# A change to a kernel

A Trainium2 kernel in Tile. Each change is traced through the code before it is run; then its result is given, and at the end why.

## The inputs

From the reference program:

~~~python
D_MODEL = 2048
BATCH = 1
SEQ = 256
DEPTH = 2
HEAD_DIM = 128
SGU_GROUPS = 8
SGU_CHUNK = 128
SGU_WIDTH = SGU_GROUPS * HEAD_DIM
NSA_HEADS = 8
NSA_KV_GROUPS = 2
NSA_REP = NSA_HEADS // NSA_KV_GROUPS
NSA_WIDTH = NSA_HEADS * HEAD_DIM
KV_WIDTH = NSA_KV_GROUPS * HEAD_DIM
CMP_LEN = 32
CMP_STRIDE = 16
SLC_LEN = 64
SLC_TOP_N = 16
WINDOW = 512
Q_BLOCK = 128
N_BRANCH = 3
FORCE_SCORE = 1e9
EVEN_IN_WIDTH = 2 * SGU_WIDTH + NSA_WIDTH + 6 * KV_WIDTH + N_BRANCH * NSA_HEADS
EVEN_MIX_WIDTH = SGU_WIDTH + NSA_WIDTH
CONV_WIDTH = D_MODEL
CONV_K = 3
D_FF = -(-8 * D_MODEL // (3 * 256)) * 256
N_EVEN = (DEPTH + 1) // 2
N_ODD = DEPTH // 2
EPS = 1e-6
NEG = -1e30
kernel_name = 'hybrid_sgu_nsa_shortconv_trunk'
_drawn_inputs = setup_inputs
def setup_inputs(seed: int = 0) -> dict:
    key = jax.random.key(seed)
    ks = jax.random.split(key, 24)
    nrm = lambda k, shape, fan_in: jax.random.normal(k, shape, jnp.float32) * fan_in ** -0.5
    gain = lambda k, shape: 1.0 + 0.1 * jax.random.normal(k, shape, jnp.float32)
    return {
        'x': jax.random.normal(ks[0], (BATCH, SEQ, D_MODEL), jnp.float32),
        'norm_mix': gain(ks[1], (DEPTH, D_MODEL)),
        'norm_ffn': gain(ks[2], (DEPTH, D_MODEL)),
        'norm_f': gain(ks[3], (D_MODEL,)),
        'w_in_ab': nrm(ks[4], (N_EVEN, D_MODEL, EVEN_IN_WIDTH), D_MODEL),
        'w_out_ab': nrm(ks[5], (N_EVEN, EVEN_MIX_WIDTH, D_MODEL), EVEN_MIX_WIDTH),
        'sgu_w': nrm(ks[6], (N_EVEN, SGU_GROUPS, SGU_CHUNK, SGU_CHUNK), SGU_CHUNK),
        'sgu_b': gain(ks[7], (N_EVEN, SGU_GROUPS, SGU_CHUNK)),
        'sgu_g': gain(ks[8], (N_EVEN, SGU_GROUPS, HEAD_DIM)),
        'cmp_pe_k': 0.1 * jax.random.normal(ks[9], (N_EVEN, CMP_LEN, HEAD_DIM), jnp.float32),
        'cmp_w1_k': nrm(ks[10], (N_EVEN, CMP_LEN, HEAD_DIM, HEAD_DIM), CMP_LEN * HEAD_DIM),
        'cmp_w2_k': nrm(ks[11], (N_EVEN, HEAD_DIM, HEAD_DIM), HEAD_DIM),
        'cmp_pe_v': 0.1 * jax.random.normal(ks[12], (N_EVEN, CMP_LEN, HEAD_DIM), jnp.float32),
        'cmp_w1_v': nrm(ks[13], (N_EVEN, CMP_LEN, HEAD_DIM, HEAD_DIM), CMP_LEN * HEAD_DIM),
        'cmp_w2_v': nrm(ks[14], (N_EVEN, HEAD_DIM, HEAD_DIM), HEAD_DIM),
        'w_in_c': nrm(ks[15], (N_ODD, D_MODEL, 3 * CONV_WIDTH), D_MODEL),
        'conv_w': nrm(ks[16], (N_ODD, CONV_K, CONV_WIDTH), CONV_K),
        'w_out_c': nrm(ks[17], (N_ODD, CONV_WIDTH, D_MODEL), CONV_WIDTH),
        'w_gate': nrm(ks[18], (DEPTH, D_MODEL, D_FF), D_MODEL),
        'w_up': nrm(ks[19], (DEPTH, D_MODEL, D_FF), D_MODEL),
        'w_down': nrm(ks[20], (DEPTH, D_FF, D_MODEL), D_FF),
    }
def setup_inputs(seed=0):
    import zlib
    import numpy as np
    out = dict(_drawn_inputs(seed))
    spreads = {}
    factors = {'cmp_pe_k': 8.0}
    for name, (base, spread) in spreads.items():
        noise = np.random.default_rng([zlib.crc32(name.encode()), seed]).standard_normal(out[name].shape)
        drawn = base * np.exp(spread * noise) if base else spread * noise
        out[name] = __import__('jax').numpy.asarray(drawn.astype(out[name].dtype))
    for name, factor in factors.items():
        out[name] = (out[name] * factor).astype(out[name].dtype)
    return out
~~~

## The kernel

This version passes the check below. Parts that the changes do not touch are left out, as marked.

~~~python
from contextlib import ExitStack
import concourse.bass as bass
import concourse.tile as tile
from concourse import mybir
from concourse.masks import make_identity
from concourse._compat import with_exitstack
F32 = mybir.dt.float32
BF16 = mybir.dt.bfloat16
F32R = mybir.dt.float32r
AF = mybir.ActivationFunctionType
ALU = mybir.AluOpType
AX = mybir.AxisListType
P = 128
S = 256
MT = 2
D = 2048
KT = D // P
DFF = 5632
FKT = DFF // P
NW = 512
EPS = 1e-6
HEADS = 8
GELU_A = 0.7978845608028654
GELU_B = 0.044715
NEG = -1e30
RAWS = 6
MORE = 2
TS = 2
LATE_PAD = 32
AHEAD = 3
# ... lines 31 to 46 stand in the diff
        self.ring, self.slot = [(parts, i) for i in range(AHEAD + 1)], 0
        self.sums = None
        self.raw_plan, self.units = [], []
        self.raw, self.hl, self.home = {}, {}, {}
        self.loaded = self.split_to = 0
        self.free = [raws] * RAWS
        self.soon = {}
        self.hooks = {}
        self.at_unit = 0
        self.turn = 0
    def plan(self, ap):
        self.raw_plan.append(ap)
        return len(self.raw_plan) - 1
    def bank(self, key):
        return self.psum[key in FREE].tile([P, NW], F32, name="pm" if key in FREE else "pg")
    def widen(self, pool):
        self.ring.insert(self.slot, (pool, len(self.ring)))
        self.sums = pool
        self.free += [pool] * MORE
    def gemm(self, w, groups, n0, src, done, tail=0, between=None):
        chunk = {"ps": None, "done": done}
        for gi, g in enumerate(groups):
            k0, gk = g if isinstance(g, tuple) else (g, 4)
            for k in range(k0, k0 + gk, 2):
                ri = self.plan(w[k * P:(k + 2) * P, n0:n0 + NW].rearrange("(k p) n -> p k n", p=P))
                self.units.append({"raw": ri, "k0": k, "src": src, "chunk": chunk, "frees": 1, "first": gi == 0 and k == k0,
                                   "last": gi == len(groups) - 1 and k == k0 + gk - 2, "tail": 0})
            if between and gi < len(groups) - 1:
                ap, use = between.pop(0)
                self.units.append({"raw": self.plan(ap), "use": use, "frees": 1})
        if tail:
            self.units[-tail]["tail"] = tail
    def block(self, ws, form, src, begun, summed, done):
        order, pattern = form
        first = len(self.units)
        chunk = {"banks": {}, "uses": {}}
        queue = {"n": [], "s": []}
        for kp, seven in order:
            k0 = 2 * kp
            wk = [w[(kb + k0) * P:(kb + k0 + 2) * P, n0:n0 + NW].rearrange("(k p) n -> p k n", p=P) for w, kb, n0 in ws]
            def t(k, m, k0=k0):
                return lambda: src.tile(k0 + k, m)
            def s(i, kp=kp):
                return lambda: src.sum(kp, i)
            if not seven:
                for n in range(2):
                    queue["n"].append((wk[n], {"frees": 1, "mms": [(k, t(k, m), BANK[n][m]) for m in range(MT)
                                                                    for k in range(2)]}))
            else:
                queue["s"].append((wk, t, s))
                queue["s"].extend([None] * 3)
        for c in pattern.replace(" ", ""):
            item = queue[c].pop(0)
            if c == "n":
# ... lines 101 to 124 left out
                chunk["uses"].setdefault(key, []).append((len(self.units), x))
            self.units.append(u)
        assert not queue["n"] and not queue["s"]
        self.on(last_sum, lambda: summed(0, chunk["banks"]))
        self.on(last_sum + 1, lambda: summed(1, chunk["banks"]))
        end = len(self.units)
        self.soon[end - 1] = lambda: done(0, chunk["banks"])
        self.soon[end] = lambda: done(1, chunk["banks"])
        for u, fn in begun:
            self.on(first + u, fn)
    def on(self, unit, fn, *args):
        self.hooks.setdefault(unit, []).append(lambda: fn(*args))
    def at(self, delay, fn):
        self.hooks.setdefault(self.at_unit + delay, []).append(fn)
    def load(self):
        while self.free and self.loaded < len(self.raw_plan):
            ap = self.raw_plan[self.loaded]
            pool = self.free.pop(0)
            t = pool.tile([P, 2 * NW], F32, name="raw", bufs=RAWS if pool is self.raws else MORE)
            v = t.rearrange("p (k n) -> p k n", n=NW)
            if isinstance(ap, tuple):
                (wa, wb), ts = ap
                ts.append(self.sums.tile([P, 3, NW], F32, name="ts", bufs=TS))
                self.nc.sync.dma_start(out=ts[0][:, 0], in_=wa[:, 0])
                self.nc.sync.dma_start(out=ts[0][:, 1], in_=wb[:, 1])
                for k in range(2):
                    self.nc.gpsimd.dma_start(out=ts[0][:, k], in_=wb[:, 0], accum_op=ALU.add)
                self.nc.sync.dma_start(out=v[:, 1], in_=wb[:, 1])
            else:
                self.nc.sync.dma_start(out=t.rearrange("p (k n) -> p k n", n=ap.shape[-1]), in_=ap)
            self.raw[self.loaded] = v
            self.home[self.loaded] = pool
            self.loaded += 1
    def split(self, pieces=None):
        i = self.split_to
        u = self.units[i]
        nc = self.nc
        if u.get("prep"):
            u["prep"]()
        w = u.get("w", 2)
        src = u["ts"][0][:, u["at"]:u["at"] + w] if "ts" in u else self.raw[u["raw"]]
        pool, k = self.ring[self.slot]
        self.slot = (self.slot + 1) % len(self.ring)
        hv = pool.tile([P, 2, NW], F32R, name=f"wh{k}")
        lv = pool.tile([P, 2, NW], F32R, name=f"wl{k}")
        for ks in pieces or (slice(0, w),):
            nc.scalar.activation(hv[:, ks], src[:, ks], AF.Copy)
            if "then" in u:
                u["then"]()
            nc.vector.tensor_sub(lv[:, ks], src[:, ks], hv[:, ks].bitcast(F32))
        self.hl[i] = (hv, lv)
        self.split_to += 1
        if "frees" in u:
            self.free.append(self.home[u["raw"]])
# ... lines 179 to 185 stand in the diff
        c = u["chunk"]
        if "mms" in u:
            for x, (j, op, key) in enumerate(u["mms"]):
                uses = c["uses"][key]
                if uses[0] == (i, x):
                    c["banks"][key] = self.bank(key)
                ps = c["banks"][key]
                xh, xl = op()
                nc.tensor.matmul(ps, xh, hv[:, j, :], start=uses[0] == (i, x), stop=False)
                nc.tensor.matmul(ps, xh, lv[:, j, :], start=False, stop=False)
# ... lines 196 to 202 stand in the diff
                nc.tensor.matmul(ps[m], xh, hv[:, k, :], start=u["first"] and k == 0, stop=False)
                nc.tensor.matmul(ps[m], xh, lv[:, k, :], start=False, stop=False)
                nc.tensor.matmul(ps[m], xl, hv[:, k, :], start=False, stop=u["last"] and k == 1)
    def ahead(self, i):
        while self.split_to < min(len(self.units), i + 1 + min(len(self.ring) - 1, 2 + i // 8)):
            self.split()
    def after(self, i):
        for fn in self.hooks.pop(i, []):
            fn()
    def run(self):
        n = len(self.units)
        i = 0
        while i < n:
            self.at_unit = i
            u = self.units[i]
            c = u.get("chunk")
            if c is None:
                u["use"](*self.hl[i])
                self.ahead(i)
                self.after(i)
                i += 1
                continue
            if u.get("first"):
                c["ps"] = [self.bank(k) for k in BANK[self.turn]]
                self.turn ^= 1
            if u.get("tail"):
                for j in range(i, i + u["tail"]):
                    while self.split_to <= j:
                        self.split()
                for m in range(MT):
                    for j in range(i, i + u["tail"]):
                        self.multiply(j, [m])
# ... lines 235 to 246 stand in the diff
            if u.get("last"):
                c["done"](c["ps"])
            self.after(i)
            i += 1
        while self.hooks:
            self.at_unit = min(self.hooks)
            for fn in self.hooks.pop(self.at_unit):
                fn()
@with_exitstack
def trunk(ctx: ExitStack, tc: tile.TileContext, x, norm_mix, norm_ffn, norm_f, w_in_ab, w_out_ab, sgu_w, sgu_b,
          sgu_g, cmp_pe_k, cmp_w1_k, cmp_w2_k, cmp_pe_v, cmp_w1_v, cmp_w2_v, w_in_c, conv_w, w_out_c, w_gate,
          w_up, w_down, out):
    nc = tc.nc
    ctx.enter_context(tc.manual_schedule())
    const = ctx.enter_context(tc.tile_pool(name="const", bufs=1))
    raws = ctx.enter_context(tc.tile_pool(name="raws", bufs=3))
    parts = ctx.enter_context(tc.tile_pool(name="parts", bufs=1))
    acts = ctx.enter_context(tc.tile_pool(name="acts", bufs=1))
    yp = ctx.enter_context(tc.tile_pool(name="yp", bufs=1))
    small = ctx.enter_context(tc.tile_pool(name="small", bufs=2))
    psg = ctx.enter_context(tc.tile_pool(name="psg", bufs=4, space=bass.MemoryType.PSUM))
    psm = ctx.enter_context(tc.tile_pool(name="psm", bufs=4, space=bass.MemoryType.PSUM))
    st = Stream(nc, raws, parts, (psg, psm))
    def bank():
        return st.bank(P1)
    h = acts.tile([P, MT, D], F32, name="h")
    a_h = acts.tile([P, KT, S], F32R, name="a_h")
    a_l = acts.tile([P, KT, S], F32R, name="a_l")
    row0 = const.tile([16, P], F32, name="row0")
    xt = x[0].rearrange("(m p) d -> p m d", p=P)
    def x_load(eng, c):
        eng.dma_start(out=h[:, :, c * S:(c + 1) * S], in_=xt[:, :, c * S:(c + 1) * S])
    ident = const.tile([P, P], F32, name="ident")
    make_identity(nc, ident)
    mhalf = const.tile([P, 8], F32, name="mhalf")
    nc.gpsimd.memset(mhalf, -0.5)
    def fold(n):
        t = const.tile([2 * n, n], F32, name=f"fold{n}")
        nc.gpsimd.memset(t, 0.0)
        for base in (0, -n):
            nc.gpsimd.affine_select(out=t, in_=t, compare_op=ALU.not_equal, fill=1.0, base=base, pattern=[[-1, n]],
                                    channel_multiplier=1)
        return t
    fold60, fold48 = fold(30), fold(24)
    gains = const.tile([P, 120], F32, name="gains")
    peT = const.tile([P, 64], F32, name="peT")
    g_mix = [gains[:, 0:16], gains[:, 16:32]]
    g_ffn = [gains[:, 32:48], gains[:, 48:64]]
    g_conv = [gains[:, 64 + 16 * j:80 + 16 * j] for j in range(3)]
    g_sgub = gains[:, 112:120]
    def rest_loads():
        t = tok.tile([P, MT, NW], F32, name="tk")
        rows, pes = t[:104, 0, :P], t[:64, 1, :P]
        rest.extend((rows, pes))
        nc.scalar.dma_start(out=rows[0:16], in_=norm_mix[1].rearrange("(k p) -> k p", p=P))
        nc.scalar.dma_start(out=rows[16:48], in_=norm_ffn.rearrange("l (k p) -> (l k) p", p=P))
        nc.scalar.dma_start(out=rows[48:96], in_=conv_w.rearrange("o j (k p) -> (o j k) p", p=P))
        nc.scalar.dma_start(out=rows[96:104], in_=sgu_b[0])
        nc.scalar.dma_start(out=pes[0:32], in_=cmp_pe_k[0])
        nc.scalar.dma_start(out=pes[32:64], in_=cmp_pe_v[0])
    rest = []
    def rest_T():
        rows, pes = rest
        t = bank()
        nc.tensor.transpose(t[:, :104], rows, ident[:104, :104])
        nc.tensor.transpose(t[:, 104:168], pes, ident[:64, :64])
        nc.vector.tensor_copy(gains[:, 16:], t[:, :104])
        nc.vector.tensor_copy(peT, t[:, 104:168])
    def transposed_bank(src, c):
        t = bank()
        for k in range(2):
            for m in range(MT):
                nc.tensor.transpose(t[:, k * S + m * P:k * S + (m + 1) * P], src[:, m, c + k * P:c + (k + 1) * P], ident)
        return t.rearrange("p (k s) -> p k s", s=S)
    def transposed(src, c0):
        return [transposed_bank(src, c0 + 2 * b * P) for b in range(2)]
    def split_T(banks, dst, kt0, gain):
        dh, dl = dst
        for b, t in enumerate(banks):
            k0 = kt0 + 2 * b
            if gain is None:
                nc.scalar.activation(dh[:, k0:k0 + 2, :], t, AF.Copy)
                nc.vector.tensor_sub(dl[:, k0:k0 + 2, :], t, dh[:, k0:k0 + 2, :].bitcast(F32))
            else:
                gs = [gain[:, k0 + k:k0 + k + 1] for k in range(2)]
                for k, g in enumerate(gs):
                    nc.scalar.activation(dh[:, k0 + k, :], t[:, k, :], AF.Copy, scale=g)
                for k, g in enumerate(gs):
                    nc.vector.scalar_tensor_tensor(dl[:, k0 + k, :], t[:, k, :], g, dh[:, k0 + k, :].bitcast(F32),
                                                   op0=ALU.mult, op1=ALU.subtract)
    def square_sum(src, into):
        j = small.tile([P, NW], BF16, name="junk", bufs=1)
        nc.scalar.activation(j, src, AF.Square, accum_out=into)
    def rsqrt_mean(ss, n, width, name, r=None):
        v = small.tile([P, width], F32, name="v_" + name)
        nc.vector.tensor_scalar(v, ss, 1.0 / n, EPS, op0=ALU.mult, op1=ALU.add)
        if r is None:
            r = const.tile([P, width], F32, name="r_" + name)
        nc.gpsimd.tensor_tensor(r, v, mhalf[:, :width], op=ALU.pow)
        return r
    def row_scale(ssp, name, r=None):
        ss = small.tile([P, MT], F32, name="ss")
        nc.vector.tensor_reduce(ss, ssp, axis=AX.X, op=ALU.add)
        return rsqrt_mean(ss, D, MT, name, r)
    R = {}
# ... lines 352 to 358 stand in the diff
        a = xs[:, :4]
        if gain is not None:
            for k in range(2):
                nc.scalar.activation(a[:, 2 * k:2 * k + 2], src[:, 2 * k:2 * k + 2], AF.Copy,
                                     scale=gain[:, 2 * kp + k:2 * kp + k + 1])
        elif src.space == bass.MemoryType.PSUM:
            nc.scalar.activation(a, src, AF.Copy)
        else:
            a = src
        v = a.rearrange("p (k m) c -> p k (m c)", k=2)
        nc.vector.tensor_sub(xs[:, 4:6], a[:, 0:2], a[:, 1:4:2])
# ... lines 370 to 380 stand in the diff
        st.at(1, lambda: x_split(t, dst, kp, gain))
    def open_late():
        next_region()
        pool = late["pool"] = region("late")
        pool.tile([P, LATE_PAD], F32, name="pad")
# ... lines 386 to 397 stand in the diff
            late["g"], late["u"] = g, u
            nc.scalar.activation(g[:, 0], b[P1], AF.Copy)
            return
        g, u = late["g"], late["u"]
        nc.vector.tensor_sub(u[:, 0], b[P6], g[:, 0])
        nc.vector.tensor_sub(g[:, 1], b[P7], u[:, 0])
        nc.vector.tensor_sub(u[:, 1], b[P5], g[:, 1])
        nc.vector.tensor_add(u[:, 0], b[P5], u[:, 0])
    R = {}
    def norm_from(name, gain):
        ssp = const.tile([P, MT, 4], F32, name="ssp_" + name)
        def squares(c, m):
            square_sum(h[:, m, c * NW:(c + 1) * NW], ssp[:, m, c:c + 1])
        def pair(kp):
            x_pair(h, kp * S, src_a, kp, gain)
        def scale():
            R[name] = row_scale(ssp, name)
        return squares, pair, scale
    def add_to_h(n2, squares=None):
        c0 = 2 * n2 * NW
        def sums(part, b):
            summed(part, b)
            if part:
                for n, t in enumerate((late["g"], late["u"])):
                    hs = h[:, :, c0 + n * NW:c0 + (n + 1) * NW]
                    nc.vector.tensor_add(hs, hs, t)
        def done(n, b):
            for m in range(MT):
                hs = h[:, m, c0 + n * NW:c0 + (n + 1) * NW]
                nc.vector.tensor_add(hs, b[BANK[n][m]], hs)
            if squares:
                st.at(1, lambda: [squares(2 * n2 + n, m) for m in range(MT)])
        return sums, done
    stage = ExitStack()
    def region(name, bufs=1):
        return stage.enter_context(tc.tile_pool(name=name, bufs=bufs, reuse_waits="tile"))
    def next_region():
        stage.close()
    mix = region("mix")
    tok = region("tok", 2)
    att = region("att", 2)
    xv = region("xv", 2)
    ssx = const.tile([P, MT, 4], F32, name="ssp_x")
    r0, r0q, r0h = (const.tile([P, MT], F32, name=n) for n in ("r_x", "r0q", "r0h"))
    def x_squares(c, m):
        square_sum(h[:, m, c * NW:(c + 1) * NW], ssx[:, m, c:c + 1])
    def x_scale():
        row_scale(ssx, "x", r0)
        nc.vector.tensor_scalar_mul(r0q, r0, float(P) ** -0.5)
        nc.vector.tensor_scalar_mul(r0h, r0, 0.5)
    def x_tiles(b):
        split_T([transposed_bank(h, b * S)], (a_h, a_l), 2 * b, g_mix[0])
    NC = 15
    dist, cbias, cmask = [], [], []
# ... lines 452 to 483 left out
    src_a, src_x = Operand(a_h, a_l), Operand()
# ... lines 485 to 487 left out
    def to_tok(ps, scale, width=NW):
        t = tok.tile([P, MT, NW], F32, name="tk")
        for m in range(MT):
            nc.scalar.activation(t[:, m, :width], ps[m][:, :width], AF.Copy, scale=scale[:, m:m + 1])
        return t
    xc, hid = {}, {}
    def done_cmp(ps):
        x_scale()
        t = []
        def later(i):
# ... lines 498 to 505 left out
            nc.scalar.activation(xc[i][:, :, 0], w, AF.Copy)
# ... lines 507 to 525 left out
    def cmp_gelu(i, hv):
        t = bank()[:, :2 * NC]
        nc.tensor.matmul(t, hv, fold60, start=True, stop=True)
        v = small.tile([P, 2 * NC], F32, name="hw")
        nc.vector.tensor_copy(v, t)
        q = small.tile([P, 2 * NC], F32, name="hq")
# ... lines 532 to 567 left out
    def done_kv(br):
        def done(ps):
            t = tok.tile([P, MT, NW], F32, name="tk")
            kv[br] = mix.tile([P, MT, S], F32, name=f"kv{br}")
            for m in range(MT):
                nc.scalar.activation(t[:, m, :S], ps[m][:, :S], AF.Copy, scale=r0[:, m:m + 1])
                nc.scalar.activation(kv[br][:, m], ps[m][:, S:], AF.Copy, scale=r0[:, m:m + 1])
            def later():
                b = bank()
                for g in range(2):
                    for m in range(MT):
                        nc.tensor.transpose(b[:, g * S + m * P:g * S + (m + 1) * P], t[:, m, g * P:(g + 1) * P], ident)
                nc.vector.tensor_copy(kT[:, :, br, :], b.rearrange("p (g s) -> p g s", s=S))
            st.at(1, later)
        return done
# ... lines 583 to 587 left out
    def gate_split():
        t = xv.tile([P, 4 * S], F32R, name="xv")[:, :KT * 48].rearrange("p (k a n) -> p k a n", a=2, n=24)
        nc.scalar.activation(t[:, :, 0], wg[0], AF.Copy)
        nc.vector.tensor_sub(t[:, :, 1], wg[0], t[:, :, 0].bitcast(F32))
        wg.append(t)
    def gate_part(q):
        if q == 0:
            wg.append(bank())
        for kt in range(4 * q, 4 * q + 4):
            for xs in (a_h, a_l):
                nc.tensor.matmul(wg[2][:48, :S], wg[1][:, kt].rearrange("p a n -> p (a n)"), xs[:, kt],
                                 start=kt == 0 and xs is a_h, stop=kt == KT - 1 and xs is a_l)
# ... lines 600 to 611 left out
    def done_q(g):
        def done(ps):
# ... lines 614 to 618 left out
        return done
    pT = {}
    prob = {}
    def scores(hd, qt):
# ... lines 623 to 629 left out
        mx = small.tile([P, 2], F32, name="mx")
        nc.vector.tensor_reduce(mx, s[:, :, :n], axis=AX.X, op=ALU.max, negate=True)
        st.at(1, lambda: exponents(hd, qt, s, mx))
    def exponents(hd, qt, s, mx):
        n = (qt + 1) * P
        sm = small.tile([P, 2], F32, name="sm")
# ... lines 636 to 638 left out
    def weigh(hd, qt, s, sm):
        n = (qt + 1) * P
        cf = small.tile([P, 2], F32, name="cf")
# ... lines 642 to 646 left out
    def probs_T(hd, qt):
        g, nb = hd // 4, qt + 1
        if hd % 4 == 0:
            pT[g, qt] = att.tile([P, 2, nb, 4, P], F32, name=f"pT{qt}", bufs=1)
        s = prob.pop((hd, qt))
        t = bank()
        tv = t[:, :2 * nb * P].rearrange("p (b k q) -> p b k q", b=2, k=nb)
        for b in range(2):
            for k in range(nb):
                nc.tensor.transpose(tv[:, b, k], s[:, b, k * P:(k + 1) * P], ident)
        nc.scalar.activation(pT[g, qt][:, :, :, hd % 4, :], tv, AF.Copy)
    def compressed(g, qt):
# ... lines 659 to 664 left out
        mx = small.tile([P, 4], F32, name="cmx")
# ... lines 666 to 671 left out
    def weigh_compressed(g, qt, s):
        nc.vector.tensor_mul(s, s, cmask[qt][:, 4 * g:4 * g + 4])
        sm = small.tile([P, 4], F32, name="csm")
# ... lines 675 to 680 left out
    def compressed_T(g, qt):
        t = bank()
        nc.tensor.transpose(t[:, :P], csp[(2 * g + qt) % 2].rearrange("p r n -> p (r n)"), ident)
# ... lines 684 to 686 left out
    def values(g, qt):
        o = bank()
        p, first = pT.pop((g, qt)), True
        if src_x.h is None:
            second_operand()
        y_h, y_l = src_x.h, src_x.l
# ... lines 693 to 700 left out
        nc.scalar.activation(y_h[:, hs, qs], ov, AF.Copy)
# ... lines 702 to 714 left out
    def spatial_weights():
        for b in range(2):
            t = bank()
            for g in range(4):
                nc.tensor.transpose(t[:, g * P:(g + 1) * P], sw[:, 4 * b + g], ident)
            nc.scalar.activation(wT[:, 4 * b:4 * b + 4], t.rearrange("p (g t) -> p g t", t=P), AF.Copy)
    ssv = const.tile([P, MT, 8], F32, name="ssv")
    rv = const.tile([P, MT, 8], F32, name="rv")
    def done_v(c):
        gs = slice(4 * c, 4 * c + 4)
        def done(ps):
# ... lines 726 to 733 left out
        def norm(j):
            nc.vector.tensor_reduce(ssv[:, :, gs], j.rearrange("p m (g c) -> p m g c", c=P), axis=AX.X, op=ALU.add)
            v = small.tile([P, MT, 4], F32, name="v_v")
# ... lines 737 to 743 left out
                vs = vg[c][:, m, k * P:(k + 1) * P]
                nc.vector.scalar_tensor_tensor(vs, vs, rv[:, m, g:g + 1], sg_b[:, g * P:(g + 1) * P], op0=ALU.mult,
                                               op1=ALU.mult)
        return done
    def done_u(c):
        sp = []
        def spatial():
            for b in range(2):
                t = bank()
                for k in range(2):
                    g = 4 * c + 2 * b + k
                    kk = 2 * b + k
                    nc.tensor.matmul(t[:, k * S:(k + 1) * S], wT[:, g], vg[c][:, :, kk * P:(kk + 1) * P], start=True,
                                     stop=True)
                sp.append(t)
        def done(ps):
            t = tok.tile([P, MT, NW], F32, name="tk")
            for m in range(MT):
                nc.scalar.activation(t[:, m], ps[m], AF.Gelu_apprx_tanh, scale=r0[:, m:m + 1])
            spatial()
            st.at(1, lambda: gated(t))
        def gated(t):
            for b in range(2):
                for k in range(2):
                    g = 4 * c + 2 * b + k
                    us = t[:, :, (2 * b + k) * P:(2 * b + k + 1) * P]
                    nc.vector.scalar_tensor_tensor(us, sp[b][:, k * S:(k + 1) * S].rearrange("p (m c) -> p m c", m=MT),
                                                   g_sgub[:, g:g + 1], us, op0=ALU.add, op1=ALU.mult)
            st.at(2, lambda: split_T(transposed(t, 0), (src_x.h, src_x.l), 4 * c, None))
        return done
    cmp_units = [cmp_hidden(i, q) for i in range(2) for q in range(4)]
    st.gemm(win, [(0, 2), (2, 2), (4, 2), (6, 2), 8, 12], 3072, src_a, done_cmp)
    st.gemm(win, G4, 3584, src_a, done_kv(0))
    st.gemm(win, G4, 4096, src_a, done_kv(1), between=cmp_units)
    st.gemm(win, G4, 2048, src_a, done_q(0), between=cmp_units)
    st.gemm(win, G4, 2560, src_a, done_q(1), between=cmp_units)
    st.gemm(win, G4, 1024, src_a, done_v(0))
    st.gemm(win, G4, 1536, src_a, done_v(1))
    st.gemm(win, G4, 0, src_a, done_u(0))
    st.gemm(win, G4, 512, src_a, done_u(1))
    on = st.on
    for u in range(6):
        on(u, x_tiles, u + 2)
    for u in range(8):
        on(min(u, 6), x_squares, u // 2, u % 2)
    on(3, rest_loads)
    on(9, mix_loads)
    on(6, masks)
    on(7, rest_T)
    on(10, gate_load)
    on(14, gate_split)
    for q in range(4):
        on(16 + q, gate_part, q)
    on(24, spatial_weights)
# ... lines 798 to 804 stand in the diff
        def done(ps):
            if c == 0:
                open_late()
            for m in range(MT):
                hs = h[:, m, c * NW:(c + 1) * NW]
                nc.vector.tensor_add(hs, ps[m], hs)
                squares(c, m)
            st.at(1, lambda: pair(2 * c))
            st.at(1 if c < 3 else 2, lambda: pair(2 * c + 1))
            if c == 3:
                st.at(3, scale)
# ... lines 816 to 821 stand in the diff
            for c in range(c0, c0 + nb):
                def done(n, b, c=c, kb=4 * c0):
                    g, u = late["g"], late["u"]
                    for m in range(MT):
                        t = (g, u)[n][:, m]
                        nc.vector.tensor_add(t, b[BANK[n][m]], t)
                    def later():
                        for m in range(MT):
                            r = R[rname][:, m:m + 1]
                            if n == 0:
                                nc.scalar.activation(g[:, m], g[:, m], AF.Silu, scale=r)
                            else:
                                nc.vector.scalar_tensor_tensor(g[:, m], u[:, m], r, g[:, m], op0=ALU.mult, op1=ALU.mult)
# ... lines 835 to 841 stand in the diff
                begun[:] = [(2, lambda p=pairs: p(0)), (3, lambda p=pairs: p(1))]
            last = part == len(PARTS) - 1
            for n2 in range(2):
                if last and layer == 1 and n2 == 1:
# ... lines 846 to 852 stand in the diff
        def begin(n2):
            k = 4 * n2
            if n2 == 0:
                return [(1, lambda: (pair(0), pair(1))), (2, lambda: (pair(2), pair(3)))]
            return [(1, lambda: pair(4)), (2, lambda: pair(5)), (3, lambda: pair(6)), (4, lambda: pair(7)), (5, scale)]
        return begin
# ... lines 859 to 867 stand in the diff
    def done_cz(c):
        def done(n, b):
            if c == 0 and n == 0:
                open_conv()
            g, u = late["g"], late["u"]
            for m in range(MT):
                t = (g, u)[n][:, m]
                nc.vector.tensor_add(t, b[BANK[n][m]], t)
            def later():
                if n:
                    nc.vector.tensor_mul(g, u, g)
                else:
                    for m in range(MT):
                        nc.scalar.activation(g[:, m], g[:, m], AF.Copy, scale=cv["r2"][:, m:m + 1])
            st.at(1, later)
        def conv(b):
            if b == 0:
                cv[c] = cv["p"].tile([P, 4, S], F32, name="zc")
            v = transposed_bank(late["g"], b * S)
            def later():
                for k in range(2):
                    kt = 4 * c + 2 * b + k
                    o, z = cv[c][:, 2 * b + k], v[:, k]
                    nc.scalar.activation(o, z, AF.Copy, scale=g_conv[2][:, kt:kt + 1])
                    for j, lag in ((1, 1), (0, 2)):
                        nc.vector.scalar_tensor_tensor(o[:, lag:], z[:, :S - lag], g_conv[j][:, kt:kt + 1],
                                                       o[:, lag:], op0=ALU.mult, op1=ALU.add)
            st.at(1, later)
        return done, [(2, lambda: conv(0)), (3, lambda: conv(1))]
    def done_bg(c):
        def done(n, b):
            t = (late["g"], late["u"])[n]
            for m in range(MT):
                nc.vector.tensor_add(t[:, m], b[BANK[n][m]], t[:, m])
            def later():
                for m in range(MT):
                    nc.scalar.activation(t[:, m], t[:, m], AF.Copy, scale=R["c1"][:, m:m + 1])
            st.at(1, later)
        def gated(n, b):
            if c == 0 and n == 0 and b == 0:
                second_operand()
            y = cv[c + n][:, 2 * b:2 * b + 2]
            t = transposed_bank((late["g"], late["u"])[n], b * S)
            def later():
                nc.vector.tensor_mul(y, t, y)
                st.at(1, lambda: x_split(y.rearrange("p k (m c) -> p (k m) c", m=MT), src_x, 2 * (c + n) + b))
            st.at(1, later)
        if c == 0:
            return done, [(2, lambda: gated(0, 0)), (2, lambda: gated(0, 1)), (3, lambda: gated(1, 0)),
                          (3, lambda: gated(1, 1))]
        return done, [(2, lambda: gated(0, 0)), (3, lambda: gated(0, 1)), (4, lambda: gated(1, 0)),
                      (5, lambda: gated(1, 1))]
    order = F8
    for c in (0, 2):
        for cc in (c, c + 1):
            done, then = done_cz(cc)
            st.block([(wc, 0, D + cc * NW), (wc, 0, 2 * D + cc * NW)], order, src_a, begun[:], summed, done)
            begun[:] = then
            order = N8
        done, then = done_bg(c)
        st.block([(wc, 0, c * NW), (wc, 0, (c + 1) * NW)], N8, src_a, begun[:], summed, done)
        begun[:] = then
    squares, pair, scale = norm_from("f1", g_ffn[1])
    begin = then_pairs(pair, scale)
    for n2 in range(2):
        sums, done = add_to_h(n2, squares)
        st.block([(w_out_c[0], 0, 2 * n2 * NW), (w_out_c[0], 0, (2 * n2 + 1) * NW)], N8 if n2 else F8, src_x, begun[:], sums,
                 done)
        begun[:] = begin(n2)
# ... lines 937 to 941 left out
        nc.gpsimd.dma_start(out=nf[c], in_=norm_f[c * NW:(c + 1) * NW].partition_broadcast(P))
    def gain(c):
        hs = h[:, :, c * NW:(c + 1) * NW]
        nc.vector.tensor_mul(hs, hs, nf[c][:, None, :].to_broadcast([P, MT, NW]))
    def last_squares(c, m):
        square_sum(h[:, m, c * NW:(c + 1) * NW], ssf[:, m, c:c + 1])
    def last_begin(n2):
        def gains():
            top.close()
            nf["p"] = region("norm", 2)
            load_gain(0)
            load_gain(1)
        return [(1, gains), (3, lambda: gain(0)), (4, lambda: gain(1)), (5, lambda: (load_gain(2), load_gain(3)))]
    def last(c):
        def add(m, ps):
            hs = h[:, m, c * NW:(c + 1) * NW]
            nc.vector.tensor_add(hs, ps, hs)
            last_squares(c, m)
        def done(ps):
            for m in range(MT):
                add(m, ps[m])
            st.at(1, lambda: gain(c))
            def partial():
                nc.vector.tensor_reduce(nf_ss, ssf[:, :, 0:3], axis=AX.X, op=ALU.add)
                nc.vector.tensor_scalar(nf_ss, nf_ss, 1.0 / D, EPS, op0=ALU.mult, op1=ALU.add)
            st.at(2, partial)
        def done_tail(m, ps):
            add(m, ps)
            v = small.tile([P, 1], F32, name="nf_v")
            nc.vector.scalar_tensor_tensor(v, ssf[:, m, 3:4], 1.0 / D, nf_ss[:, m:m + 1], op0=ALU.mult, op1=ALU.add)
            r = small.tile([P, 1], F32, name="nf_r")
            nc.gpsimd.tensor_tensor(r, v, mhalf[:, :1], op=ALU.pow)
            hm = h[:, m]
            nc.vector.tensor_mul(hm[:, 3 * NW:], hm[:, 3 * NW:], nf[3])
            for q, dma in zip((0, 3, 1, 2), (nc.sync, nc.scalar, nc.sync, nc.scalar)):
                hs = hm[:, q * NW:(q + 1) * NW]
                if q == 0:
                    nc.scalar.activation(hs, hs, AF.Copy, scale=r)
                else:
                    nc.vector.tensor_scalar_mul(hs, hs, r)
                dma.dma_start(out=ov[:, m, q * NW:(q + 1) * NW], in_=hs)
        return done_tail if c == 3 else done
    nf_ss = const.tile([P, MT], F32, name="nf_ss")
    feed_forward(1, "f1", (last_squares, last_begin))
    u0 = len(st.units)
    for c in (2, 3):
        w = w_down[1][4 * sum(PARTS[:2]) * P:]
        st.gemm(w, [0, 4, 8], c * NW, src_x, last(c), tail=AHEAD + 1 if c == 3 else 0)
    for u, fn in begun:
        on(u0 + u, fn)
    nc.sync.dma_start(out=row0, in_=norm_mix[0].rearrange("(k p) -> k p", p=P))
    x_load(nc.sync, 0)
    one = small.tile([P, 1], F32, name="one")
    nc.scalar.activation(one, mhalf[:, :1], AF.Copy)
# ... lines 996 to 1005 stand in the diff
    for b in range(3):
        st.free = free[:2]
        st.load()
        if b < 2:
# ... lines 1010 to 1023 stand in the diff
        'cmp_w2_k', 'cmp_pe_v', 'cmp_w1_v', 'cmp_w2_v', 'w_in_c', 'conv_w', 'w_out_c', 'w_gate', 'w_up', 'w_down']
_OUTS = [((1, 256, 2048), 'float32')]
def kernel(**inputs):
    import numpy as _np
    import concourse.bacc as _bacc
    import concourse.tile as _tile
    from concourse import mybir as _mybir
    from concourse.bass_utils import run_bass_kernel_spmd as _run
    nc = _bacc.Bacc("TRN2", target_bir_lowering=False, num_devices=1)
    arrays, args = {}, []
    for name in _INS:
        a = _np.ascontiguousarray(inputs[name])
        arrays[f"in_{name}_dram"] = a
        args.append(nc.dram_tensor(f"in_{name}_dram", a.shape, _mybir.dt.from_np(a.dtype), kind="ExternalInput").ap())
    for i, (shape, dtype) in enumerate(_OUTS):
        dt = _mybir.dt.from_np(_np.dtype(dtype))
        args.append(nc.dram_tensor(f"out_{i}_dram", shape, dt, kind="ExternalOutput").ap())
    with _tile.TileContext(nc) as tc:
        trunk(tc, *args)
    r = _run(nc, [arrays], core_ids=[0])
    got = tuple(r.results[0][f"out_{i}_dram"] for i in range(len(_OUTS)))
    return got[0]
~~~

## The check

Each version is built for the chip and then run in the instruction-level simulator with its race detector on. The run must end, and the outputs must be finite and agree with the reference within bounds. A version can fail by a data race, a semaphore race, a deadlock, NaN or inf, wrong values, a read of memory that it has not written, or a refusal by the build. The simulator fills memory that was never written with NaN and refuses most reads of bytes that still belong to an earlier tile. Tile gives a tile its slot at its first write; tiles of one tag take their slots in the order in which the code first writes them, while other ready work may be reordered; a deadlock over slots is found when the kernel is built. The race detector takes semaphore waits and drains, with what follows from them, as order. Queue order serves between TensorE's matmuls and transposes, except in the row-tile case below; on another engine it does not order a compute instruction's write after an earlier compute instruction's read, whatever the distance. It also counts as data races, when nothing orders them, two engines on one PSUM bank and 32-partition quadrant, reads included; two matmuls from different row tiles of one tiling mode into one bank and quadrant; and two Pool instructions in which different Q7 cores both read or both write the same 16 partitions, the cores being counted from each operand's start partition. A wait on an engine's compute instruction covers its earlier compute instructions. Most reads of SBUF or PSUM bytes last written under another tensor's name are refused, padding included.

## Change 1, to the kernel above

~~~diff
--- before.py
+++ after.py
@@ -31,16 +31,18 @@
 PROBS, VALUES = 4, 6
 PARTS = (4, 4, 3)
 SUMS = {4: 0, 6: 1}
+THIRD = 2
 BANK = ((1, 3), (2, 7))
 P1, P5, P6, P7 = FREE = (0, 4, 5, 6)
 class Operand:
-    def __init__(self, h=None, l=None, sh=None, sl=None):
-        self.h, self.l, self.sh, self.sl = h, l, sh, sl
+    def __init__(self, h=None, l=None):
+        self.h, self.l, self.sums = h, l, {}
     def tile(self, kt, m):
         sl = slice(m * P, (m + 1) * P)
         return self.h[:, kt, sl], self.l[:, kt, sl]
     def sum(self, kp, i):
-        return self.sh[:, SUMS[kp], i], self.sl[:, SUMS[kp], i]
+        h, l = self.sums[kp]
+        return h[:, i], l[:, i]
 class Stream:
     def __init__(self, nc, raws, parts, psum):
         self.nc, self.raws, self.psum = nc, raws, psum
@@ -179,7 +181,7 @@
             if u["frees"] != 1:
                 self.free.append(self.home[u["frees"][0]])
         self.load()
-    def multiply(self, i, ms=range(MT), ks=range(2)):
+    def multiply(self, i, ms=range(MT)):
         nc = self.nc
         u = self.units[i]
         hv, lv = self.hl[i]
@@ -196,7 +198,7 @@
                 nc.tensor.matmul(ps, xl, hv[:, j, :], start=False, stop=uses[-1] == (i, x))
             return
         ps = c["ps"]
-        for k in ks:
+        for k in range(2):
             kt = u["k0"] + k
             for m in ms:
                 xh, xl = u["src"].tile(kt, m)
@@ -235,12 +237,7 @@
                     c["done"](m, c["ps"][m])
                 i += u["tail"]
                 continue
-            if i == 0:
-                self.multiply(i, ks=[0])
-                self.midway()
-                self.multiply(i, ks=[1])
-            else:
-                self.multiply(i)
+            self.multiply(i)
             if i in self.soon:
                 self.soon[i]()
             self.ahead(i)
@@ -352,7 +349,7 @@
     late = {}
     def x_split(src, dst, kp, gain=None):
         ks = slice(2 * kp, 2 * kp + 2)
-        if kp not in SUMS:
+        if kp not in dst.sums:
             split_T([src.rearrange("p (k m) c -> p k (m c)", k=2)], (dst.h, dst.l), 2 * kp, gain)
             return
         xs = late["pool"].tile([P, 8, P], F32, name="xs")
@@ -370,11 +367,11 @@
         nc.vector.tensor_sub(xs[:, 6], a[:, 0], xs[:, 5])
         nc.vector.tensor_sub(xs[:, 7], a[:, 2], xs[:, 6])
         def parts():
-            i = SUMS[kp]
+            sh, sl = dst.sums[kp]
             nc.scalar.activation(dst.h[:, ks], v, AF.Copy)
-            nc.scalar.activation(dst.sh[:, i], xs[:, 4:], AF.Copy)
+            nc.scalar.activation(sh, xs[:, 4:], AF.Copy)
             nc.vector.tensor_sub(dst.l[:, ks], v, dst.h[:, ks].bitcast(F32))
-            nc.vector.tensor_sub(dst.sl[:, i], xs[:, 4:], dst.sh[:, i].bitcast(F32))
+            nc.vector.tensor_sub(sl, xs[:, 4:], sh.bitcast(F32))
         st.at(1, parts)
     def x_pair(src, c, dst, kp, gain=None):
         t = transposed_bank(src, c).rearrange("p k (m c) -> p (k m) c", m=MT)
@@ -386,12 +383,14 @@
         for n in ("a", "x"):
             for x in "hl":
                 late[n + x] = pool.tile([P, len(SUMS), 4, P], F32R, name=f"s{n}_{x}")
-        src_a.sh, src_a.sl = late["ah"], late["al"]
+        src_a.sums = {kp: (late["ah"][:, i], late["al"][:, i]) for kp, i in SUMS.items()}
         st.widen(pool)
-    def second_operand():
+    def second_operand(third=None):
         src_x.h, src_x.l = (yp.tile([P, KT, S], F32R, name=f"y{i}") for i in range(2))
         if late:
-            src_x.sh, src_x.sl = late["xh"], late["xl"]
+            src_x.sums = {kp: (late["xh"][:, i], late["xl"][:, i]) for kp, i in SUMS.items()}
+        if third:
+            src_x.sums[THIRD] = third
     def summed(part, b):
         if part == 0:
             g, u = (late["pool"].tile([P, MT, NW], F32, name=n) for n in ("ga", "ub"))
@@ -798,7 +797,8 @@
     attention(42, 2)
     N8 = [(k, k in SUMS) for k in range(8)], "nnnnn sns sns sns sns nnn"
     F8 = [(k, k in (4, 6)) for k in range(8)], "nnnnnn sns sns sns sns nn"
-    N6 = [(k, k in SUMS) for k in range(6)], "nnn nn sn sn sn s nn"
+    D8 = [(k, k in SUMS or k == THIRD) for k in range(8)], "nn sns sns sns sns sns sns nn"
+    D6 = [(k, k in (4, THIRD)) for k in range(6)], "nn sns sns sns sns nn"
     begun = []
     f0 = norm_from("f0", g_ffn[0])
     def out_ab(c, squares, pair, scale):
@@ -816,6 +816,8 @@
         return done
     for c in range(4):
         st.gemm(w_out_ab[0], [0, 8, 12, 4], c * NW, src_x, out_ab(c, *f0))
+    top = ExitStack()
+    third = []
     def feed_forward(layer, rname, norm):
         c0 = 0
         for part, nb in enumerate(PARTS):
@@ -835,7 +837,11 @@
                     st.at(1, later)
                 def pairs(b, c=c, c0=c0):
                     if c == c0 and b == 0:
-                        second_operand()
+                        if c == 0:
+                            top.close()
+                            pool = top.enter_context(tc.tile_pool(name="third", bufs=1, reuse_waits="tile"))
+                            third[:] = [pool.tile([P, 4, P], F32R, name=f"t{i}") for i in range(2)]
+                        second_operand(third)
                     x_pair(late["g"], b * S, src_x, 2 * (c - c0) + b)
                 st.block([(w_gate[layer], 0, c * NW), (w_up[layer], 0, c * NW)], F8 if c == 0 else N8, src_a, begun[:],
                          summed, done)
@@ -846,7 +852,7 @@
                     break
                 sums, done = add_to_h(n2, norm[0] if last else None)
                 ws = [(w_down[layer], 4 * c0, 2 * n2 * NW), (w_down[layer], 4 * c0, (2 * n2 + 1) * NW)]
-                st.block(ws, N8 if nb == 4 else N6, src_x, begun[:], sums, done)
+                st.block(ws, D8 if nb == 4 else D6, src_x, begun[:], sums, done)
                 begun[:] = norm[1](n2) if last else []
             c0 += nb
     def then_pairs(pair, scale):
@@ -859,9 +865,9 @@
     squares, pair, scale = norm_from("c1", g_mix[1])
     feed_forward(0, "f0", (squares, then_pairs(pair, scale)))
     cv = {}
-    top = ExitStack()
     wc = w_in_c[0]
     def open_conv():
+        top.close()
         cv["p"] = top.enter_context(tc.tile_pool(name="convt", bufs=2, reuse_waits="tile"))
         r2 = cv["r2"] = const.tile([P, MT], F32, name="r2")
         nc.vector.tensor_mul(r2, R["c1"], R["c1"])
@@ -996,10 +1002,8 @@
     g_ps = bank()
     def keep_warm(n):
         for _ in range(n):
-            nc.tensor.matmul(g_ps[:, P:], zeros[:, :P], zeros[:, P:], start=True, stop=True)
-    zeros = small.tile([P, NW], BF16, name="junk", bufs=1)
-    nc.vector.memset(zeros, 0.0)
-    keep_warm(6)
+            nc.tensor.transpose(g_ps[:, P:2 * P], ident, ident)
+    keep_warm(8)
     nc.tensor.transpose(g_ps[:, :16], row0, ident[:16, :16])
     nc.vector.tensor_copy(gains[:, :16], g_ps[:, :16])
     free = st.free
@@ -1010,14 +1014,12 @@
             x_load(nc.sync, b + 1)
     keep_warm(3)
     x_tiles(0)
-    keep_warm(8)
+    keep_warm(4)
     st.split((slice(0, 1), slice(1, 2)))
     for c in range(3, 8):
         x_load(nc.scalar, c)
-    def midway():
-        x_tiles(1)
-        st.split()
-    st.midway = midway
+    x_tiles(1)
+    st.split()
     st.run()
     stage.close()
 _INS = ['x', 'norm_mix', 'norm_ffn', 'norm_f', 'w_in_ab', 'w_out_ab', 'sgu_w', 'sgu_b', 'sgu_g', 'cmp_pe_k', 'cmp_w1_k',
~~~

### Trace

1. Hunks, in order.
   - `THIRD = 2`. `Operand` swaps `sh/sl` for a dict `sums` (kp to a pair of APs).
   - `multiply` loses `ks`.
   - `run` loses the `i == 0` special case.
   - `x_split` tests `dst.sums` and writes `sh, sl` from it.
   - `open_late` and `second_operand(third)` fill the dicts.
   - `D8` and `D6` replace `N8` and `N6` for the down blocks.
   - `top` moves up; a pool `third` with tiles `t0`, `t1` [128,4,128] F32R opens under it.
   - `open_conv` closes `top` first.
   - Warm-up matmuls on `zeros` become transposes of `ident` into `g_ps[:, P:2 * P]`.
   - `x_tiles(1)` and the second split move ahead of `st.run()`.

2. Do the patterns consume the queues exactly? In D8, k=2,4,6 are seven-product: 3×4 = 12 s; five other k give 10 n. "nn" + six "sns" + "nn" has 12 s and 10 n. In D6, k=2,4 give 8 s and k=0,1,3,5 give 8 n; "nn" + four "sns" + "nn" has 8 and 8. `assert not queue["n"] and not queue["s"]` holds.

3. Block tail. D8 has 22 units, its last s at 19. Taking `last_sum` as the third s of the last group (its setting is left out), `summed` runs at 17 and 18, and `done(0)` at `soon[end - 1]` = 21. D6: 11, 12, 15. F8, which also ends in "nn", has 15, 16, 19. `summed(1)` therefore still precedes `done(0)`. The head is n for k=0 on chunk 0 and then on chunk 1, as in N8, so the `done(1)` at the next block's unit 0 comes before unit 1 opens those banks.

4. Is every sum written before it is read? In a four-chunk part, chunk c0+3's pairs run in D8 at hooks 2 and 3. kp=6: transpose at 2, `x_split` at 3, `parts` at 4; the s units of k=6 are within 14..19. kp=7: 3, 4, 5; read at 20, 21. kp=2 comes from chunk c0+1, two blocks earlier. In D6, kp=4 is written by 4 and read from 8; kp=5 by 5, read at 14. All in time.

5. Does kp=2 take the sum path? `second_operand(third)` runs at c == c0, b == 0, before the first `x_pair` into `src_x`, and sets `src_x.sums[THIRD] = third`. At kp=2 `x_split` finds it, fills `xs[:, :8]`, and `parts` writes all of `t0` and `t1`. `third[:]` refills the same list in layer 1. `xs` has one slot; the next user is kp=4, one chunk later.

6. Other operands. `src_a.sums` is set by `open_late` at c == 0, before `pair` runs one unit later. The conv path calls `second_operand()` without a third, so its dict holds only 4 and 6, matching N8 and F8 of `w_out_c`. The last two gemm chunks use only `tile`. No stale key is looked up.

7. Lifetimes under `top`. Layer 0 opens `third` in the hook at unit 2 of chunk 1's block, above `late`. It is last read in the final D6 of layer 0; `open_conv` closes it in the first conv block's `done(0)`, after all those multiplies. Layer 1's chunk 0 pairs close `convt`; its last readers are `x_split` and `parts` inside the first `w_out_c` block, long before. `gains` closes layer 1's `third` at unit 1 of the first closing gemm; the n2=0 D6 was the last reader. Old bytes are not read under a new name.

8. Space. `third` is 2 × 4 × 128 × 4 = 4096 bytes per partition; `convt` in the same place takes 2 × 4096. Growth is nil there.

9. `TS = 2` with three seven-product groups in a row: can the third `ts` lock? Its first write is on the sync queue and waits for the first group's splits. Those need weight loads issued earlier on that queue, and ring slots freed by earlier multiplies. The wait points backwards. The lines that assign raws inside a group are left out, so the distance cannot be counted, but no cycle appears.

10. PSUM pool `psm` has four slots, shared by P1, P5, P6, P7 and the transposes, and s now starts at unit 2. In layer 0's last D6 (n2=1), hook 1 makes two transposed banks. Unit 2 opens its FREE banks (which ones is left out). Hook 2 then makes two more, before the first two are read, because the `begun` entry was registered earlier than `x_split`. So up to five or more tiles want four slots. Is that a cycle?

11. The late transposes wait on PE for the first two banks. Their readers are the `split_T` activations on ScalarE and subtractions on VectorE, which come next in code. Ahead of them on those queues is the split of unit 6. With five ring entries it reuses unit 1's slot, whose matmuls are earlier on PE. Nothing there needs the blocked transposes. Other ready work goes on while a first write waits, so the slots come free. Unit 4 then waits in the same way for the other two. This is a stall, not a loop.

12. In the n2=0 D blocks the hooks at 2 and 3 hold one transpose each; `x_split` releases the first one unit later. Unit 2's units carry at most two products of seven, so they fit beside it.

13. Start. `x_tiles(0)` writes kt 0 and 1 for unit 0; `x_tiles(1)` writes kt 2 and 3 for unit 1 from columns 256..511, loaded by `x_load(nc.sync, b + 1)`. Hooks supply `x_tiles(u + 2)` for the rest. `midway` has no remaining caller.

14. Warm-up. `ident` is F32 in SBUF, written by `make_identity`; the output is F32 in PSUM, as a transpose requires by the Trainium skill's PSUM page (input dtype written uncast). Columns 128..255 stay inside one bank and away from `[:, :16]`. The `gains` copy on VectorE shares the bank, and Tile serialises same-bank pairs of two engines. Dropping the `zeros` memset removes only its own reads.

15. Values. The kp=2 product uses the same seven-product algebra, accumulated in D8 over three groups rather than two; the high/low split is unchanged. The added rounding is slight.

16. Forecast: a pass. The riskiest new access is the crowd on `psm` in D6's n2=1 block; it is closed by the `split_T` reads, which depend only on earlier PE work. A build deadlock over those slots, or over `ts`, is the remaining way to fail.

Verdict before the run: it passes the check (chance of passing: 68 in 100).

### Result

The version passed the check. It also gave the right result on a Trainium2 chip.

## Why change 1 passed

A near version deadlocked:

~~~text
DeadlockException: Deadlock detected!
Tile xs_4442 (needed by I-4443, InstActivation from kernel.py::362) is waiting for a slot of tag 'xs' (without tag= or offset=, a tile's tag is its name) of pool 'late' (bufs=1); all of that tag's slots are held by xs_4416.
Tile raw_4462 (needed by I-4463, InstDMACopy from kernel.py::156) is waiting for a slot of tag 'raw' (without tag= or offset=, a tile's tag is its name) of pool 'raws' (bufs=6); all of that tag's slots are held by raw_4264, raw_4300, raw_4325, raw_4387, raw_4438, raw_4440.
[cut]
~~~

From that version to this one:

~~~diff
--- before.py
+++ after.py
@@ -32,5 +32,5 @@
 PARTS = (4, 4, 3)
 SUMS = {4: 0, 6: 1}
-THIRD = 5
+THIRD = 2
 BANK = ((1, 3), (2, 7))
 P1, P5, P6, P7 = FREE = (0, 4, 5, 6)
~~~

The tightest place is the single `xs` slot of pool `late` (the message gives bufs=1). `x_split` writes `xs`; `parts` reads it one unit later.

The entries of `begun` are registered before the run. At unit 3 the second pair therefore queues its `x_split` for unit 4 before the first pair's `x_split` queues its `parts` there. If both pairs took the sum path, the second `xs` would be written, in code order, ahead of the reads that free the first.

`THIRD = 2` keeps this right. The sum pairs into `src_x` are then kp 2, 4 and 6, each the first pair of its chunk, and their neighbours 3, 5 and 7 leave `x_split` at `if kp not in dst.sums`. Before the next `xs` comes, `parts` has run.

The near version, with `THIRD = 5`, makes kp 4 and 5 neighbours in one chunk. Its message fits: an activation needing `xs_4442` waits while `xs_4416` holds the slot, likely kp 5 behind kp 4. The activations in `parts` that would free it come later in code on ScalarE. The full `raw` slots likely follow from that stall.

The deciding rule comes from the check's slot order, the manual schedule and the message.

The trace in hindsight. The forecast was right. Step 5 decided it: one `xs` slot, and "the next user is kp=4, one chunk later", which recounts correctly. It did not work out that the neighbour's `x_split` precedes `parts` at unit 4, the order that rules out two sum pairs one unit apart.

Step 11 leans on "Other ready work goes on while a first write waits". The near run likely contradicts this under the manual schedule: `parts`, later on ScalarE, did not pass the waiting activation. Its conclusion holds without those words, since the `split_T` readers stand on other engines than the waiting transposes and need only earlier PE work.

Step 4 gives kp=7 a third unit, 5; kp 7 takes no `parts` and ends in `x_split` at unit 4. The slip changes nothing, since kp 7 is read at 20 and 21.

Step 16 called the `psm` crowd riskiest; the nearest failure lay in `xs`.

Steps 3, 9 and 10 rested partly on left-out lines. The pass settles the doubts over `psm` and `ts` slots at build.

To carry over. When a change sends another index through a path that holds a one-slot tile across a deferred hook, list the hooks of neighbouring indices in registration order. Check that the reads freeing the slot precede the next first write on that engine.
